# A change to a kernel

A Trainium2 kernel in raw Bass. Each change is traced through the code before it is run; then its result is given, and at the end why.

## The inputs

From the reference program:

~~~python
D_MODEL = 1024
BATCH = 1
SEQ = 256
DEPTH = 2
HEAD_DIM = 64
N_MIX_HEADS = D_MODEL // HEAD_DIM
CONV_WIDTH = D_MODEL // 4
CONV_GROUPS = CONV_WIDTH // HEAD_DIM
RET_HEADS = (N_MIX_HEADS - CONV_GROUPS) // 2
MOBA_HEADS = N_MIX_HEADS - CONV_GROUPS - RET_HEADS
RET_WIDTH = RET_HEADS * HEAD_DIM
MOBA_WIDTH = MOBA_HEADS * HEAD_DIM
IN_COLS = 4 * RET_WIDTH + 3 * MOBA_WIDTH + 3 * CONV_WIDTH
CONV_K = 3
RET_CHUNK = 128
MOBA_BLOCK = 256
MOBA_TOPK = 3
MOBA_Q_CHUNK = 16
REL_BUCKETS = 32
REL_MAX_DIST = 128
ROPE_BASE = 10000.0
D_FF = 256 * ((8 * D_MODEL // 3 + 255) // 256)
DN_ALPHA = (2.0 * DEPTH) ** 0.25
DN_BETA = (8.0 * DEPTH) ** -0.25
LN_EPS = 1e-5
F32 = jnp.float32
CTX_LEN = 256
GRID_W = 64
N_Q_HEADS = 8
N_KV_HEADS = 2
GQA_GROUP = N_Q_HEADS // N_KV_HEADS
Q_WIDTH = N_Q_HEADS * HEAD_DIM
KV_WIDTH = N_KV_HEADS * HEAD_DIM
CONV_WIDTH_2 = D_MODEL - Q_WIDTH
CONV_KERNEL = 31
IN_COLS_2 = Q_WIDTH + 2 * KV_WIDTH + 2 * CONV_WIDTH_2
Q_BLOCK = 128
def setup_inputs(seed=0):
    out = dict(first_inputs(seed))
    for name, value in second_inputs(seed + 1).items():
        if name != "x":
            out[name + "_2"] = value
    return out
def setup_inputs(seed=0):
    import zlib
    import numpy as np
    out = dict(_drawn_inputs(seed))
    spreads = {}
    factors = {'rel_bias': 3.522,
     'q_gain_2': 8.0,
     'k_gain_2': 8.0,
     'conv_b_2': 3.861,
     'ln_g_2': 4.602,
     'ln_b_2': 5.14,
     'beta_attn_2': 5.265,
     'beta_conv_2': 5.383,
     'final_g_2': 2.825}
    for name, (base, spread) in spreads.items():
        noise = np.random.default_rng([zlib.crc32(name.encode()), seed]).standard_normal(out[name].shape)
        drawn = base * np.exp(spread * noise) if base else spread * noise
        out[name] = __import__('jax').numpy.asarray(drawn.astype(out[name].dtype))
    for name, factor in factors.items():
        out[name] = (out[name] * factor).astype(out[name].dtype)
    return out
~~~

## The kernel

This version passes the check below. Parts that the changes do not touch are left out, as marked.

~~~python
from contextlib import ExitStack
import concourse.bass as bass
import numpy as np
from concourse import mybir
F32 = mybir.dt.float32
I32 = mybir.dt.int32
U32 = mybir.dt.uint32
ALU = mybir.AluOpType
ACT = mybir.ActivationFunctionType
AX = mybir.AxisListType.X
P = 128
D = 1024
S = 256
TT = S // P
DK = D // P
L = 2
HD = 64
# ... lines 18 to 21 left out
FT = FF // P
# ... lines 23 to 26 left out
QH, KVH = 8, 2
QW, KVW = QH * HD, KVH * HD
CW2, TAPS2 = 512, 31
HALO = TAPS2 // 2
QKV2 = QW + 2 * KVW
RMS_EPS = 1e-6
EH, EK, TOPK = 8, 128, 16
PICKS = EH * TOPK
N_EXP = EK * EK
LOW = -3.0e38
RING = 8
RING2 = 16
WS = 4
# ... lines 40 to 44 left out
class Groups:
    def __init__(self):
        self.n, self.at = 0, {}
    def mark(self, *name):
        self.n += 1
        self.at[name] = self.n
        return 1
    def of(self, *name):
        return self.at[name]
class Banks:
    def __init__(self, pe, banks):
        self.pe, self.banks, self.i, self.read_out = pe, banks, 0, {}
    def take(self, sem, value):
        b = self.banks[self.i % len(self.banks)]
# ... lines 59 to 64 stand in the diff
        self.read_out[b] = (sem, value)
class Count:
    def __init__(self):
        self.n, self.reg, self.per = 0, 0, 0
    def next(self, step=1):
# ... lines 70 to 79 left out
def program(nc, A, out):
    with ExitStack() as ctx:
        sems, named = [], {}
        def sem(name):
            sems.append(ctx.enter_context(nc.semaphore(name)))
            return sems[-1]
        def sbuf(name, shape, dt=F32, at=None):
            named[name] = named.get(name, 0) + 1
            name += f"_{named[name]}" if named[name] > 1 else ""
            return (at or ctx).enter_context(nc.sbuf_tensor(name, shape, dt))
# ... lines 90 to 94 left out
        inputs_loaded = sem("inputs_loaded")
        rows_loaded = sem("rows_loaded")
        late_rows_loaded = sem("late_rows_loaded")
        weights_loaded = [sem(f"weights_loaded{i}") for i in range(WS)]
        stored = sem("stored")
        groups_done = sem("groups_done")
# ... lines 101 to 105 left out
        stat_ready = sem("stat_ready")
        root_ready = sem("root_ready")
        norm_ready = sem("norm_ready")
        xT_ready = sem("xT_ready")
        cols_ready = sem("cols_ready")
        proj_ready = sem("proj_ready")
        conv_in_ready = sem("conv_in_ready")
        rot_ready = sem("rot_ready")
        qkT_ready = sem("qkT_ready")
# ... lines 115 to 117 left out
        ret_ready = sem("ret_ready")
        attn_ready = sem("attn_ready")
# ... lines 120 to 126 stand in the diff
        catT_ready = sem("catT_ready")
        mix_read = sem("mix_read")
        h_ready = sem("h_ready")
# ... lines 130 to 138 left out
        picks_ready = sem("picks_ready")
        idx_copied = sem("idx_copied")
        gather_issued = sem("gather_issued")
        rows_used = sem("rows_used")
        dots_ready = sem("dots_ready")
        gelu_ready = sem("gelu_ready")
        coef_ready = sem("coef_ready")
        def phase_end():
            nc.all_engine_barrier(sems_to_clear=range(sems[0].num, sems[-1].num + 1))
# ... lines 148 to 153 stand in the diff
        flip = C[:, C_FLIP:C_FLIP + P]
        iota16 = C[:, C_IOTA:C_IOTA + TOPK]
# ... lines 156 to 158 left out
        X = sbuf("X", [P, TT, D])
        W = sbuf("W", [P, WS, WCOL])
        XT = sbuf("XT", [P, DK, S])
        CT = sbuf("CT", [P, DK, S])
        ROWS = sbuf("ROWS", [P, RING, D])
# ... lines 164 to 170 stand in the diff
        DOT = sbuf("DOT", [P, TT, PICKS])
        DOTS = sbuf("DOTS", [P, RING2])
        SC = sbuf("SC", [P, 16])
# ... lines 174 to 176 left out
        COEF = sbuf("COEF", [P, TT, PICKS])
        BASE = sbuf("BASE", [P, 1])
        KTC = sbuf("KTC", [P, L, KVH, S])
        VC = sbuf("VC", [P, L, TT, KVW])
        st = sbuf("st", [P, 2, 20])
        rt = sbuf("rt", [P, 2, 20])
        ri = sbuf("ri", [P, 2, 20])
        PS = ctx.enter_context(nc.psum_tensor("PS", [P, 8, 512], F32))
# ... lines 185 to 188 left out
        def wview(name, l):
            return A[name].rearrange("l (k p) n -> l p k n", p=P)[l]
        def wslot(s, k, n):
            return W[:, s, 0:k * n].rearrange("p (k n) -> p k n", k=k)
        def dve_chain(dve):
            count = Count()
            def link(ins):
                ins.then_inc(dve_step, 1)
                dve.wait_ge(dve_step, count.next())
            link.count = count
            return link
        def transposes(pe, banks, groups, name, src, n_k, sem_, base, width=P):
            for j in range(0, n_k, 2):
                b = banks.take(sem_, base + j // 2 + 1)
                for k in range(j, min(j + 2, n_k)):
                    for t in range(TT):
                        o = ((k - j) * TT + t) * P
                        ins = nc.tensor.transpose(PS[:, b, o:o + P], src(t, k), ident)
                ins.then_inc(groups_done, groups.mark(name, j // 2))
                groups.at[name, j // 2, "bank"] = b
        def matmul_rows(pe, b, cols, lhs, rhs, n_k, start=True, stop=True):
            for k in range(n_k):
                ins = nc.tensor.matmul(PS[:, b, cols[0]:cols[1]], lhs(k), rhs(k),
                                       start=start and k == 0, stop=stop and k == n_k - 1)
            return ins
        def weights_in(pe, chunk):
            pe.wait_ge(weights_loaded[chunk % WS], 16 * (chunk // WS + 1))
        BESIDE = (lambda k: ROWS[:, k, :], row_landed, RING)
        ALONE = (lambda k: W[:, k // 4, (k % 4) * D:(k % 4 + 1) * D], row_landed2, RING2)
        def gather_rows(pool, ring, table, src, n0, n=PICKS):
# ... lines 219 to 245 left out
        def sum_round(dve, ring, acc, coef, n, before):
            slot, landed, size = ring
            for k in range(size):
                dve.wait_ge(landed[k], (n + before) * 16 + 16)
                dve.wait_ge(rows_used, n * size + size + k)
                nc.vector.scalar_tensor_tensor(acc, slot(k), coef(k), acc, ALU.mult, ALU.add).then_inc(rows_used, 1)
        NPIECE = 6 * D // 512
        def mod_sp(sp, l, w0, slot_used, xt_used=None):
# ... lines 254 to 320 left out
                def _(sp):
                    sp.dma_start(SCR[0:8, :], A["c_2"].rearrange("o (k p) -> (o k) p", p=P)).then_inc(inputs_loaded, 16)
                    sp.dma_start(SCR[8:16, :], A["c_ctx_2"].rearrange("(k p) -> k p", p=P)).then_inc(inputs_loaded, 16)
                    sp.dma_start(C[:], A["consts"]).then_inc(consts_loaded, 16)
                    sp.dma_start(REL[0:REL_BUCKETS, :], A["rel_bias"]).then_inc(inputs_loaded, 16)
                    sp.dma_start(BUCK[:], A["buckets"]).then_inc(inputs_loaded, 16)
                    sp.dma_start(X[:], x_dram).then_inc(rows_loaded, 16)
                    mod_sp(sp, 0, 0, lambda c: groups.of("mod", c - WS))
                    sp.wait_ge(rows_loaded, 16)
# ... lines 330 to 350 left out
                def _(dve):
                    link = dve_chain(dve)
                    link(nc.vector.memset(ONE[:], 1.0))
                    link(nc.vector.memset(REL[REL_BUCKETS:REL_BUCKETS + 1, :], 1.0))
                    link(nc.vector.memset(eps[:, 0:1], LN_EPS))
                    nc.vector.memset(eps[:, 1:2], RMS_EPS)
                    nc.vector.memset(BASE[:], 0.0)
                    dve.wait_ge(groups_done, groups.of("sc"))
                    nc.vector.tensor_copy(SC[:], PS[:, 0, 0:16]).then_inc(cols_ready, 1)
                @block.gpsimd
                def _(pool):
                    mod_pool(pool, 0, 0)
# ... lines 363 to 403 left out
        CHUNKS2 = [("w_in_2", 0, 512), ("w_in_2", 512, 256), ("w_in_2", 768, 512), ("w_in_2", 1280, 512),
                   ("w_o_2", 0, 512), ("w_o_2", 512, 512), ("peer_wq_2", 0, 512), ("peer_wq_2", 512, 512)]
        CONV_STEP = 12
# ... lines 407 to 413 stand in the diff
            nc.tensor.transpose(PS[:, b, 136:152], B["MODR"][:], ident[0:16, 0:16]).then_inc(
                groups_done, groups.mark("cols"))
            pe.wait_ge(norm_ready, TT)
            transposes(pe, banks, groups, "xT", lambda t, k: CT_tok(B)[:, t, k * P:(k + 1) * P], DK, xT_ready, 0)
            pe.wait_ge(xT_ready, 4)
            for c, (o, n) in enumerate(((0, 512), (512, 256))):
                weights_in(pe, c)
                for t in range(TT):
                    b = banks.take(proj_ready, c * TT + t + 1)
                    matmul_rows(pe, b, (0, n), lambda k: XT[:, k, t * P:(t + 1) * P],
                                lambda k: wslot(c, DK, n)[:, k, :], DK).then_inc(
                        groups_done, groups.mark("proj", c, t))
                    groups.at["proj", c, t, "bank"] = b
            for j in range(8):
# ... lines 428 to 431 left out
                matmul_rows(pe, b, (0, S), lambda k: wslot(c, DK, 512)[:, k, (j % 4) * P:(j % 4 + 1) * P],
                            lambda k: XT[:, k, :], DK).then_inc(groups_done, groups.mark("u", j))
                groups.at["u", j, "bank"] = b
            pe.wait_ge(rot_ready, 1)
            transposes(pe, banks, groups, "qk", lambda t, k: B["QR"][:, t, k * P:(k + 1) * P], 6, qkT_ready, 0)
# ... lines 437 to 442 stand in the diff
                    q0 = HD * (h % 2)
                    b = banks.take(probs_ready, i + 1)
                    nc.tensor.matmul(PS[:, b, 0:nk], B["QT"][q0:q0 + HD, h // 2, t * P:(t + 1) * P],
# ... lines 446 to 453 stand in the diff
                            ins = nc.tensor.transpose(PS[:, b, j * P:(j + 1) * P], B["U"][:, j, t * P:(t + 1) * P], ident)
                        ins.then_inc(groups_done, groups.mark("convT", t))
                        groups.at["convT", t, "bank"] = b
                if 2 <= i < n + 2:
# ... lines 458 to 462 left out
                    ins.then_inc(groups_done, groups.mark("pT", j))
# ... lines 464 to 500 left out
            for t in range(TT):
# ... lines 502 to 521 left out
                for g in range(4):
# ... lines 523 to 529 left out
                    ins.then_inc(groups_done, groups.mark("ps", t, g))
                    groups.at["ps", t, g, "bank"] = b
# ... lines 532 to 553 stand in the diff
            for i in range(3):
                sp.dma_start(B["ROW"][i], m[:, (2 + i) * D:(3 + i) * D].to_broadcast([P, D])).then_inc(inputs_loaded, 16)
            for c in range(4, 8):
# ... lines 557 to 559 left out
                sp.dma_start(wslot(c % WS, DK, n), wview(name, l)[:, :, o:o + n]).then_inc(weights_loaded[c % WS], 16)
            sp.wait_ge(rot_ready, 1)
# ... lines 562 to 564 left out
        def root(act, n, i, scale, e):
            act.wait_ge(stat_ready, i + 1)
            nc.scalar.activation(rt[:, i % 2, 0:n], st[:, i % 2, 0:n], ACT.Sqrt, bias=eps[:, e:e + 1],
                                 scale=scale).then_inc(root_ready, 1)
        def stream_act(act, groups, B, l, latent):
# ... lines 570 to 592 left out
            for j in range(3):
                b = bank("qk", j)
                if j < 2:
                    nc.scalar.copy(B["QT"][:, 2 * j:2 * j + 2, :].rearrange("p k s -> p (k s)"), PS[:, b, :]
                                   ).then_inc(qkT_ready, 1)
                else:
                    nc.scalar.copy(B["KT"][:, :, nk - S:nk], PS[:, b, :].rearrange("p (k s) -> p k s", k=KVH)
# ... lines 600 to 605 stand in the diff
                    act.wait_ge(act_in_ready, 1)
                    nc.scalar.activation(B["Y"], B["Y"], ACT.Silu).then_inc(act_out_ready, 1)
                if i < n:
# ... lines 609 to 611 left out
                    nc.scalar.activation(B["PR"][:, i % 2, 0:nk], PS[:, groups.at["score", i, "bank"], 0:nk], ACT.Exp,
                                         bias=B["NMAX"][:, i:i + 1], accum_out=B["SUM"][:, 0, i:i + 1]
# ... lines 614 to 634 left out
            for t in range(TT):
# ... lines 636 to 645 left out
                for g in range(4):
                    b = bank("ps", t, g)
                    dst = B["SC"][t].rearrange("p (h c k) -> p h c k", c=2, k=EK)[:, (g // 2) * 4:(g // 2) * 4 + 4, g % 2, :]
                    nc.scalar.copy(dst, PS[:, b, :].rearrange("p (h k) -> p h k", h=4)).then_inc(score_read, 1)
# ... lines 650 to 669 stand in the diff
                ins.then_inc(stat_ready, 1)
                cur["stat"] += 1
            def inverse(i, n):
                dve.wait_ge(root_ready, i + 1)
                link(nc.vector.reciprocal(ri[:, i % 2, 0:n], rt[:, i % 2, 0:n]))
                return ri[:, i % 2]
# ... lines 676 to 687 left out
            for t in range(TT):
                nc.vector.tensor_scalar(CT_tok(B)[:, t, :], SRC[:, t, :], r[:, t:t + 1], None, ALU.mult).then_inc(norm_ready, 1)
            dve.wait_ge(groups_done, groups.of("cols"))
# ... lines 691 to 697 stand in the diff
            link(nc.vector.memset(B["PAD"][:, :, HALO + S:S + 2 * HALO], 0.0))
            dve.wait_ge(proj_ready, 4)
            q = B["PROJ"][:, :, 0:640].rearrange("p t (h d) -> p t h d", h=10)
            sq = B["QR"][:, :, 0:640].rearrange("p t (h d) -> p t h d", h=10)
# ... lines 702 to 709 left out
            if latent:
                cos, sin = angles(C_COS2), angles(C_SIN2)
                for a, b in ((0, 8), (8, 10)):
                    src = B["PROJ"][:, :, a * HD:b * HD].rearrange("p t (h d) -> p t h d", h=b - a)
# ... lines 714 to 742 left out
            nc.vector.tensor_tensor(B["PAD"][:, :, HALO:HALO + S], B["U"][:, 0:4, :], B["U"][:, 4:8, :], ALU.mult).then_inc(pad_ready, 1)
# ... lines 744 to 749 left out
                        ins = nc.vector.tensor_scalar(B["U"][:, j, :], B["PAD"][:, j, 0:S], tap, B["COLC"][:, j, TAPS2:TAPS2 + 1], ALU.mult, ALU.add)
                    else:
                        ins = nc.vector.scalar_tensor_tensor(B["U"][:, j, :], B["PAD"][:, j, k:k + S], tap, B["U"][:, j, :], ALU.mult, ALU.add)
# ... lines 753 to 811 left out
                link(nc.vector.scalar_tensor_tensor(H[:, t, :], SRC[:, t, :], r[:, 0:1], B["ROW"][2], ALU.mult, ALU.mult))
                nc.vector.tensor_tensor(H[:, t, :], H[:, t, :], B["ROW"][1], ALU.add).then_inc(h_ready, 1)
# ... lines 814 to 826 left out
            def search_keys(t, h0, h1):
                dve.wait_ge(score_read, 4 * t + h1 // 2)
                best(B["TV"], B["TI"], B["SC"][t].rearrange("p (g k) -> p g k", k=EK), range(2 * h0, 2 * h1))
                link(nc.vector.tensor_copy(B["TF"][:, 2 * h0:2 * h1, :], B["TI"][:, 2 * h0:2 * h1, :]))
            def search_pairs(t, h0, h1):
# ... lines 832 to 850 left out
                nc.vector.tensor_scalar(IDX[:, t, picks], B["EI"][:, 0, picks], BASE[:, 0:1], None, ALU.add).then_inc(picks_ready, 1)
# ... lines 852 to 855 left out
            def softmax_tail(t):
                dve.wait_ge(act_out_ready, 2 + t)
                ei = B["EI"][:, 2 + t, :].rearrange("p (h k) -> p h k", h=EH)
                link(nc.vector.tensor_reduce(B["SUM"][:, 0, 0:EH], ei, AX, ALU.add))
# ... lines 860 to 866 stand in the diff
            with nc.Block() as block:
                groups = Groups()
                @block.tensor
                def _(pe):
                    banks = stream_pe(pe, groups, B, False)
                    mod_pe(pe, banks, groups, len(CHUNKS2))
                @block.sync
                def _(sp):
                    sp.dma_start(CX[:], ctx_dram).then_inc(consts_loaded, 16)
                    stream_sp(sp, groups, B, 0, 1)
                    sp.wait_ge(merged_ready, 4)
                    sp.dma_start(cx_dram, CX[:].rearrange("p t d -> p (t d)")).then_inc(stored, 16)
                    used = {8: ("mix", 0, 1), 9: ("mix", 1, 1), 10: ("pq", 1, 0), 11: ("pq", 1, 1)}
                    mod_sp(sp, 1, len(CHUNKS2), lambda c: groups.of(*used[c]) if c in used else groups.of("mod", c - len(CHUNKS2) - WS),
                           lambda: groups.of("pq", TT - 1, 1))
# ... lines 882 to 888 stand in the diff
                        softmax_act(act, B, t)
# ... lines 890 to 896 stand in the diff
                    for t in range(TT):
# ... lines 898 to 904 stand in the diff
            PROJ = sbuf("PROJ1", [P, TT, QKV1], at=ph)
# ... lines 906 to 911 left out
            COLS = sbuf("COLS", [P, 3 * FT + 6], at=ph)
            ALPHAI = sbuf("ALPHAI", [P, P], at=ph)
            NM = sbuf("NM1", [P, 2 * MOBA_H], at=ph)
            SUM = sbuf("SUM1", [P, 2, 2 * MOBA_H], at=ph)
# ... lines 916 to 937 left out
            V_ROUNDS = PICKS // RING
            with nc.Fori(0, L) as l:
                with nc.Block() as block:
# ... lines 941 to 1074 left out
                    def _(sp):
# ... lines 1076 to 1116 left out
                        with sp.Fori(0, (PAIRS - 3) // 2) as it:
# ... lines 1118 to 1120 left out
                            load_down(it * 2 + 3, 1)
                            sp.wait_ge(groups_done, it * per + groups.of("up", 2, 1))
# ... lines 1123 to 1128 stand in the diff
                            act.wait_ge(groups_done, groups.of(*name))
                            return groups.at[name + ("bank",)]
                        for j in range(DK // 2):
                            b = bank("xT", j)
                            nc.scalar.copy(XT[:, 2 * j:2 * j + 2, :].rearrange("p k s -> p (k s)"), PS[:, b, :]).then_inc(xT_ready, 1)
                        for c, (o, n) in enumerate(PROJ_CH):
                            for t in range(TT):
                                b = bank("proj", c, t)
                                nc.scalar.copy(PROJ[:, t, o:o + n], PS[:, b, 0:n]).then_inc(proj_ready, 1)
# ... lines 1138 to 1185 left out
                    def _(dve):
# ... lines 1187 to 1342 left out
                        with dve.Fori(0, (PAIRS - 3) // 2) as it:
                            link.count.enter(it, 4)
                            hidden(2, 0, it * 2 + 2, it * 2, it * per, 2, it * 3 + 2)
# ... lines 1346 to 1353 stand in the diff
                    @block.gpsimd
                    def _(pool):
                        idx = IDX[:].rearrange("p t n -> p (t n)")
# ... lines 1357 to 1469 stand in the diff
                        for h in (0, EH // 2):
                            search_keys(0, h, h + EH // 2)
                            search_pairs(0, h, h + EH // 2)
                        link(nc.vector.memset(ACC[:], 0.0))
                        def dot_rounds(t, first, n):
                            with dve.Fori(first, first + n) as e:
# ... lines 1476 to 1504 stand in the diff
                            for i in range(2):
                                pool.wait_ge(picks_ready, 2 * t + i + 1)
# ... lines 1507 to 1510 left out
        with ExitStack() as ph:
            FG = sbuf("FG", [P, D], at=ph)
            with nc.Block() as block:
                @block.sync
                def _(sp):
                    sp.dma_start(FG[:], A["final_g_2"].rearrange("(o n) -> o n", o=1).to_broadcast([P, D])).then_inc(rows_loaded, 16)
                    for t in range(TT):
                        sp.wait_ge(norm_ready, t + 1)
                        sp.dma_start(out_dram[:, t, :], X[:, t, :]).then_inc(stored, 16)
                    sp.wait_ge(stored, 16 * TT)
                @block.scalar
                def _(act):
                    root(act, TT, 0, 1.0 / D, 1)
# ... lines 1524 to 1547 left out
    for c0, table in ((C_COS1, np.cos(ang1.astype(np.float64))), (C_SIN1, np.sin(ang1.astype(np.float64))),
                      (C_COS2, np.cos(ang2.astype(np.float64))), (C_SIN2, np.sin(ang2.astype(np.float64)))):
# ... lines 1550 to 1587 left out
~~~

## The check

Each version is built for the chip and then run in the instruction-level simulator with its race detector on. The run must end, and the outputs must be finite and agree with the reference within bounds. A version can fail by a data race, a semaphore race, a deadlock, NaN or inf, wrong values, a read of memory that it has not written, or a refusal by the build. The simulator fills memory that was never written with NaN and refuses most reads of bytes that still belong to an earlier tile. The race detector takes semaphore waits and drains, with what follows from them, as order. Queue order serves between TensorE's matmuls and transposes, except in the row-tile case below; on another engine it does not order a compute instruction's write after an earlier compute instruction's read, whatever the distance. It also counts as data races, when nothing orders them, two engines on one PSUM bank and 32-partition quadrant, reads included; two matmuls from different row tiles of one tiling mode into one bank and quadrant; and two Pool instructions in which different Q7 cores both read or both write the same 16 partitions, the cores being counted from each operand's start partition. A wait on an engine's compute instruction covers its earlier compute instructions. Most reads of SBUF or PSUM bytes last written under another tensor's name are refused, padding included.

## Change 1, to the kernel above

~~~diff
--- before.py
+++ after.py
@@ -59,6 +59,13 @@
         self.i += 1
         self.hold(b, sem, value)
         return b
+    def in_turn(self):
+        n = len(self.banks)
+        return [self.banks[(self.i + j) % n] for j in range(n)]
+    def leave_out(self, b):
+        self.banks, self.i = [x for x in self.in_turn() if x != b], 0
+    def put_back(self, b):
+        self.banks, self.i = [b] + self.in_turn(), 0
     def hold(self, b, sem, value):
         if b in self.read_out:
             self.pe.wait_ge(*self.read_out[b])
@@ -120,7 +127,8 @@
         conv_ready = sem("conv_ready")
         conv_read = sem("conv_read")
         pad_ready = sem("pad_ready")
-        pool_step = sem("pool_step")
+        diag_ready = sem("diag_ready")
+        keys_loaded = sem("keys_loaded")
         act_in_ready = sem("act_in_ready")
         act_out_ready = sem("act_out_ready")
         merged_ready = sem("merged_ready")
@@ -148,6 +156,7 @@
         mod_dram = nc.dram_tensor("mod_dram", (L, 2, 6 * D), F32, kind="Internal").ap()
         rel_dram = nc.dram_tensor("rel_dram", (MOBA_H, 2 * S - 1), F32, kind="Internal")
         bias_dram = nc.dram_tensor("bias_dram", (P, MOBA_H * 3 * P), F32, kind="Internal").ap()
+        cs_dram = nc.dram_tensor("cs_dram", (L, P, D), F32, kind="Internal").ap()
         cx_dram = nc.dram_tensor("cx_dram", (P, TT * D), F32, kind="Internal").ap()
         C = sbuf("C", [P, C_END])
         ident = C[:, C_ID:C_ID + P]
@@ -164,7 +173,6 @@
         H = sbuf("H", [P, TT, D])
         ACC = sbuf("ACC", [P, TT, D])
         PROD = sbuf("PROD", [P, D])
-        G2ROW = XT[:].rearrange("p k s -> p (k s)")[:, 0:D]
         IDX = sbuf("IDX", [P, TT, PICKS], I32)
         IDXS = sbuf("IDXS", [P, 2, RING2], I32)
         WGT = sbuf("WGT", [P, TT, PICKS])
@@ -407,7 +415,7 @@
         def stream_pe(pe, groups, B, latent):
             banks = Banks(pe, [0, 1, 2, 3, 4, 5])
             nk = 2 * S if latent else S
-            pe.wait_ge(rows_loaded, 16 * 6)
+            pe.wait_ge(rows_loaded, 16 * 5)
             b = banks.take(cols_ready, 1)
             for j in range(CW2 // P):
                 nc.tensor.transpose(PS[:, b, j * 34:j * 34 + 34], B["COLR"][:, j * P:(j + 1) * P], ident[0:34, 0:34])
@@ -437,6 +445,8 @@
             pe.wait_ge(qkT_ready, 3)
             n = TT * QH
             nb = nk // P
+            banks.leave_out(5)
+            banks.hold(5, conv_ready, 2)
             for i in range(n + 3):
                 if i < n:
                     t, h = divmod(i, QH)
@@ -446,8 +456,16 @@
                                      B["KT"][q0:q0 + HD, h // (QH // KVH), 0:nk], start=True, stop=True
                                      ).then_inc(groups_done, groups.mark("score", i))
                     groups.at["score", i, "bank"] = b
+                for k in range(3 * i, min(3 * i + 3, TAPS2)):
+                    pe.wait_ge(diag_ready, k + 1)
+                    if k == 0:
+                        pe.wait_ge(pad_ready, 1)
+                    ins = nc.tensor.matmul(PS[:, 5, 0:S], diag(k), B["PAD"][:, 3, k:k + S], start=k == 0, stop=k == TAPS2 - 1)
+                    if k == TAPS2 - 1:
+                        ins.then_inc(groups_done, groups.mark("conv"))
                 if i == CONV_STEP:
                     pe.wait_ge(conv_ready, 2)
+                    banks.put_back(5)
                     for t in range(TT):
                         b = banks.take(conv_read, t + 1)
                         for j in range(CW2 // P):
@@ -532,22 +550,19 @@
             return banks
         def CT_tok(B):
             return CT[:].rearrange("p k s -> p (k s)").rearrange("p (t d) -> p t d", t=TT)
-        def stream_rows(act, B, l, who):
-            m = mod_dram[l][who:who + 1]
-            act.dma_start(B["MODR"][:], m[:, 0:2 * D].rearrange("o (k p) -> (o k) p", p=P)).then_inc(rows_loaded, 16)
-            act.dma_start(B["COLR"][0:TAPS2, :], A["conv_w_2"][l]).then_inc(rows_loaded, 16)
-            for i, name in enumerate(("conv_b_2", "beta_attn_2", "beta_conv_2")):
-                act.dma_start(B["COLR"][TAPS2 + i:TAPS2 + i + 1, :], A[name].rearrange("(o l) n -> l o n", o=1)[l]
-                              ).then_inc(rows_loaded, 16)
-            act.dma_start(B["GAIN"][:, 0, :], A["q_gain_2"].rearrange("(o l) n -> l o n", o=1)[l].to_broadcast([P, HD])
-                          ).then_inc(rows_loaded, 16)
         def stream_sp(sp, groups, B, l, who):
             m = mod_dram[l][who:who + 1]
+            sp.dma_start(B["MODR"][:], m[:, 0:2 * D].rearrange("o (k p) -> (o k) p", p=P)).then_inc(rows_loaded, 16)
+            sp.dma_start(B["COLR"][0:TAPS2, :], A["conv_w_2"][l]).then_inc(rows_loaded, 16)
+            for i, name in enumerate(("conv_b_2", "beta_attn_2", "beta_conv_2")):
+                sp.dma_start(B["COLR"][TAPS2 + i:TAPS2 + i + 1, :], A[name].rearrange("(o l) n -> l o n", o=1)[l]
+                             ).then_inc(rows_loaded, 16)
             for c in range(4):
                 name, o, n = CHUNKS2[c]
                 sp.dma_start(wslot(c, DK, n), wview(name, l)[:, :, o:o + n]).then_inc(weights_loaded[c], 16)
-            sp.dma_start(B["GAIN"][:, 1, :], A["k_gain_2"].rearrange("(o l) n -> l o n", o=1)[l].to_broadcast([P, HD])
-                         ).then_inc(inputs_loaded, 16)
+            for i, name in enumerate(("q_gain_2", "k_gain_2")):
+                sp.dma_start(B["GAIN"][:, i, :], A[name].rearrange("(o l) n -> l o n", o=1)[l].to_broadcast([P, HD])
+                             ).then_inc(inputs_loaded, 16)
             for i, name in enumerate(("ln_g_2", "ln_b_2")):
                 sp.dma_start(B["LNR"][:, i, :], A[name].rearrange("(o l) n -> l o n", o=1)[l].to_broadcast([P, CW2])
                              ).then_inc(inputs_loaded, 16)
@@ -600,6 +615,9 @@
                                    ).then_inc(qkT_ready, 1)
             n = TT * QH
             for i in range(n + 2):
+                if i == CONV_STEP - 1:
+                    act.wait_ge(groups_done, groups.of("conv"))
+                    nc.scalar.activation(B["U"][:, 3, :], PS[:, 5, 0:S], ACT.Identity, bias=B["COLC"][:, 3, TAPS2:TAPS2 + 1]).then_inc(conv_ready, 1)
                 if i == CONV_STEP + 1:
                     root(act, TT, 2, 1.0, 0)
                 if i == n:
@@ -650,20 +668,15 @@
         def softmax_act(act, B, t):
             act.wait_ge(act_in_ready, 2 + t)
             nc.scalar.activation(B["EI"][:, 2 + t, :], B["EI"][:, 2 + t, :], ACT.Exp).then_inc(act_out_ready, 1)
-        def stream_pool(pool, B):
-            pool.wait_ge(pad_ready, 1)
-            out = B["U"][:, 3, :]
+        def diag(k):
+            side = (CT if k < 16 else XT)[:].rearrange("p k s -> p (k s)")
+            return side[:, (k % 16) * P:(k % 16 + 1) * P]
+        def stream_pool(pool, groups, B):
+            pool.wait_ge(cols_ready, 1)
             for k in range(TAPS2):
-                tap, src = B["COLC"][:, 3, k:k + 1], B["PAD"][:, 3, k:k + S]
-                if k == 0:
-                    nc.gpsimd.tensor_scalar(out, src, tap, B["COLC"][:, 3, TAPS2:TAPS2 + 1], ALU.mult, ALU.add).then_inc(pool_step, 1)
-                    continue
-                prod = PROD[:, (k % 2) * S:(k % 2 + 1) * S]
-                nc.gpsimd.tensor_scalar(prod, src, tap, None, ALU.mult).then_inc(pool_step, 1)
-                pool.wait_ge(pool_step, 2 * k)
-                nc.gpsimd.tensor_tensor(out, out, prod, ALU.add).then_inc(pool_step, 1)
-            pool.wait_ge(pool_step, 2 * TAPS2 - 1)
-            pool.sem_inc(conv_ready, 1)
+                if k in (0, 16):
+                    pool.wait_ge(groups_done, groups.of(*{0: ("xT", DK // 2 - 1), 16: ("u", 7)}[k]))
+                nc.gpsimd.tensor_scalar(diag(k), ident, B["COLC"][:, 3, k:k + 1], None, ALU.mult).then_inc(diag_ready, 1)
         def stream_dve(dve, link, groups, B, SRC, l, latent):
             cur = {"stat": 0}
             def statistic(ins):
@@ -691,7 +704,7 @@
             nc.vector.tensor_copy(B["MODC"][:, 0:8], PS[:, 0, 136:144])
             nc.vector.tensor_scalar(B["MODC"][:, 8:16], PS[:, 0, 144:152], 1.0, None, ALU.add)
             nc.vector.tensor_copy(B["COLC"][:].rearrange("p j n -> p (j n)"), PS[:, 0, 0:136]).then_inc(cols_ready, 1)
-            dve.wait_ge(inputs_loaded, 16 * 6)
+            dve.wait_ge(inputs_loaded, 16 * 7)
             link(nc.vector.tensor_scalar(B["ROW"][2], B["ROW"][2], 1.0, None, ALU.add))
             link(nc.vector.tensor_scalar(B["GAIN"][:, 0, :], B["GAIN"][:, 0, :], HD ** -0.5, None, ALU.mult))
             nc.vector.memset(B["PAD"][:, :, 0:HALO], 0.0)
@@ -860,7 +873,7 @@
                 link(nc.vector.reciprocal(B["SUM"][:, 1, 0:EH], B["SUM"][:, 0, 0:EH]))
                 link(nc.vector.tensor_tensor(WGT[:, t, :].rearrange("p (h k) -> p h k", h=EH), ei,
                                              B["SUM"][:, 1, 0:EH].rearrange("p (h o) -> p h o", o=1).to_broadcast([P, EH, TOPK]), ALU.mult))
-            return search_keys, search_pairs, softmax_tail
+            return search_keys, search_pairs, softmax_tail, statistic, inverse
         with ExitStack() as ph:
             B = stream_buffers(ph, False)
             CX = sbuf("CX", [P, TT, D], at=ph)
@@ -882,7 +895,6 @@
                     sp.wait_ge(stored, 16)
                 @block.scalar
                 def _(act):
-                    stream_rows(act, B, 0, 1)
                     stream_act(act, groups, B, 0, False)
                     mod_act(act, groups, 16 * (NPIECE // 2))
                     for t in range(TT):
@@ -890,7 +902,7 @@
                 @block.vector
                 def _(dve):
                     dve.wait_ge(consts_loaded, 16)
-                    search_keys, search_pairs, softmax_tail = stream_dve(dve, dve_chain(dve), groups, B, CX, 0, False)
+                    search_keys, search_pairs, softmax_tail, _, _ = stream_dve(dve, dve_chain(dve), groups, B, CX, 0, False)
                     for t in range(TT):
                         search_keys(t, 0, EH)
                         search_pairs(t, 0, EH)
@@ -898,7 +910,7 @@
                         softmax_tail(t)
                 @block.gpsimd
                 def _(pool):
-                    stream_pool(pool, B)
+                    stream_pool(pool, groups, B)
                     mod_pool(pool, 1, 16 * (NPIECE // 2))
             phase_end()
         with ExitStack() as ph:
@@ -1123,6 +1135,9 @@
                             load_up(it * 2 + 4, 0)
                             sp.wait_ge(groups_done, it * per + groups.of("down", 2))
                             load_down(it * 2 + 4, 0)
+                        sp.wait_ge(rows_used, RING + 2 * PICKS)
+                        sp.dma_start(cs_dram[l], PROD[:]).then_inc(stored, 16)
+                        sp.wait_ge(stored, 16)
                     @block.scalar
                     def _(act):
                         def bank(*name):
@@ -1346,8 +1361,6 @@
                             hidden(3, 1, it * 2 + 3, it * 2, it * per, 1, it * 3 + 4)
                         link.count.leave((PAIRS - 3) // 2)
                         hidden(PAIRS - 1, 0, None, 0, 0, 2, 14)
-                        dve.wait_ge(rows_used, RING + 2 * PICKS)
-                        nc.vector.tensor_copy(ACC[:].rearrange("p t d -> p (t d)")[:, bass.ts(l, D)], PROD[:])
                         dve.wait_ge(groups_done, groups.of("down", PAIRS - 1))
                         dve.wait_ge(rows_loaded, 32)
                         norm(lambda t, n: PS[:, 4 + 2 * t + n, :], 2, D)
@@ -1357,113 +1370,112 @@
                         for i, table in enumerate(("peer_u_2", "peer_v_2")):
                             gather_rows(pool, BESIDE, table, lambda e: idx[:, bass.ds(l * PICKS + e * RING, RING)], i * PICKS)
                 phase_end()
-        with ExitStack() as ph:
-            CX = sbuf("CXK", [P, TT, D], at=ph)
-            GATE = sbuf("GATEK", [P, D], at=ph)
-            MODR = sbuf("MODRK", [16, P], at=ph)
-            MODC = sbuf("MODCK", [P, 16], at=ph)
-            GAIN = sbuf("GAINK", [P, 1, HD], at=ph)
-            KV = sbuf("KV", [P, TT, 2 * KVW], at=ph)
-            KD = sbuf("KD", [P, TT, KVH, 2, HD], at=ph)
-            XN = CT[:].rearrange("p k s -> p (k s)").rearrange("p (t d) -> p t d", t=TT)
-            with nc.Block() as block:
-                groups = Groups()
-                @block.tensor
-                def _(pe):
-                    banks = Banks(pe, list(range(8)))
-                    pe.wait_ge(inputs_loaded, 16)
-                    b = banks.take(cols_ready, 1)
-                    nc.tensor.transpose(PS[:, b, 0:16], MODR[:], ident[0:16, 0:16]).then_inc(groups_done, groups.mark("cols"))
-                    pe.wait_ge(norm_ready, TT)
-                    transposes(pe, banks, groups, "xT", lambda t, k: XN[:, t, k * P:(k + 1) * P], DK, xT_ready, 0)
-                    pe.wait_ge(xT_ready, 4)
-                    weights_in(pe, 0)
-                    for t in range(TT):
-                        b = banks.take(proj_ready, t + 1)
-                        matmul_rows(pe, b, (0, 2 * KVW), lambda k: XT[:, k, t * P:(t + 1) * P],
-                                    lambda k: wslot(0, DK, 2 * KVW)[:, k, :], DK).then_inc(groups_done, groups.mark("proj", t))
-                        groups.at["proj", t, "bank"] = b
-                    pe.wait_ge(rot_ready, 1)
-                    transposes(pe, banks, groups, "kT", lambda t, k: KD[:, t, k].rearrange("p c d -> p (c d)"), KVH, qkT_ready, 0)
-                @block.sync
-                def _(sp):
-                    sp.dma_start(CX[:].rearrange("p t d -> p (t d)"), cx_dram).then_inc(rows_loaded, 16)
-                    sp.dma_start(GATE[:], mod_dram[0, 1:2, 5 * D:6 * D].to_broadcast([P, D])).then_inc(rows_loaded, 16)
-                    sp.dma_start(GAIN[:, 0, :], A["k_gain_2"][1:2, :].to_broadcast([P, HD])).then_inc(rows_loaded, 16)
-                    sp.dma_start(MODR[:], mod_dram[1, 1:2, 0:2 * D].rearrange("o (k p) -> (o k) p", p=P)).then_inc(inputs_loaded, 16)
-                    sp.dma_start(wslot(0, DK, 2 * KVW), wview("w_in_2", 1)[:, :, QW:QKV2]).then_inc(weights_loaded[0], 16)
-                @block.scalar
-                def _(act):
-                    root(act, TT, 0, 1.0 / D, 1)
-                    act.wait_ge(cols_ready, 1)
-                    for j in range(DK // 2):
-                        act.wait_ge(groups_done, groups.of("xT", j))
-                        for k in range(2):
-                            ins = nc.scalar.activation(XT[:, 2 * j + k, :], PS[:, groups.at["xT", j, "bank"], k * S:(k + 1) * S], ACT.Identity,
-                                                       bias=MODC[:, 2 * j + k:2 * j + k + 1], scale=MODC[:, 8 + 2 * j + k:9 + 2 * j + k])
-                        ins.then_inc(xT_ready, 1)
-                    for t in range(TT):
-                        act.wait_ge(groups_done, groups.of("proj", t))
-                        nc.scalar.copy(KV[:, t, :], PS[:, groups.at["proj", t, "bank"], 0:2 * KVW]).then_inc(proj_ready, 1)
-                    root(act, TT * KVH, 1, 1.0 / HD, 1)
-                    act.wait_ge(groups_done, groups.of("kT", 0))
-                    nc.scalar.copy(KTC[:, 1], PS[:, groups.at["kT", 0, "bank"], :].rearrange("p (k s) -> p k s", k=KVH)).then_inc(qkT_ready, 1)
-                @block.vector
-                def _(dve):
-                    link = dve_chain(dve)
-                    dve.wait_ge(rows_loaded, 16 * 3)
-                    link(nc.vector.tensor_tensor(ACC[:], ACC[:], GATE[:].rearrange("p (o d) -> p o d", o=1).to_broadcast([P, TT, D]), ALU.mult))
-                    link(nc.vector.tensor_tensor(CX[:], CX[:], ACC[:], ALU.add))
-                    for t in range(TT):
-                        ins = nc.vector.tensor_tensor_reduce(PROD[:], CX[:, t, :], CX[:, t, :], 1.0, 0.0, ALU.mult, ALU.add, st[:, 0, t:t + 1])
-                        if t == 0:
-                            link(ins)
-                    ins.then_inc(stat_ready, 1)
-                    dve.wait_ge(groups_done, groups.of("cols"))
-                    nc.vector.tensor_copy(MODC[:, 0:8], PS[:, 0, 0:8])
-                    nc.vector.tensor_scalar(MODC[:, 8:16], PS[:, 0, 8:16], 1.0, None, ALU.add).then_inc(cols_ready, 1)
-                    dve.wait_ge(root_ready, 1)
-                    link(nc.vector.reciprocal(ri[:, 0, 0:TT], rt[:, 0, 0:TT]))
-                    for t in range(TT):
-                        nc.vector.tensor_scalar(XN[:, t, :], CX[:, t, :], ri[:, 0, t:t + 1], None, ALU.mult).then_inc(norm_ready, 1)
-                    dve.wait_ge(proj_ready, TT)
-                    nc.vector.tensor_copy(VC[:, 1], KV[:, :, KVW:2 * KVW])
-                    k4 = KV[:, :, 0:KVW].rearrange("p t (h d) -> p t h d", h=KVH)
-                    sq = PROD[:, 0:TT * KVW].rearrange("p (t h d) -> p t h d", t=TT, h=KVH)
-                    link(nc.vector.tensor_tensor(sq, k4, k4, ALU.mult))
-                    nc.vector.tensor_reduce(st[:, 1, 0:4].rearrange("p (t h) -> p t h", t=TT), sq, AX, ALU.add).then_inc(stat_ready, 1)
-                    dve.wait_ge(root_ready, 2)
-                    link(nc.vector.reciprocal(ri[:, 1, 0:4], rt[:, 1, 0:4]))
-                    link(nc.vector.tensor_tensor(k4, k4, ri[:, 1, 0:4].rearrange("p (t h o) -> p t h o", t=TT, o=1).to_broadcast([P, TT, KVH, HD]), ALU.mult))
-                    for c in range(2):
-                        ins = nc.vector.tensor_tensor(KD[:, :, :, c, :], k4, GAIN[:].rearrange("p (t o) d -> p t o d", t=1).to_broadcast([P, TT, KVH, HD]), ALU.mult)
-                    ins.then_inc(rot_ready, 1)
-            phase_end()
+        AR = ROWS[:].rearrange("p k d -> p (k d)")
+        KX = AR[:, 0:2 * D].rearrange("p (t d) -> p t d", t=TT)
+        KS = AR[:, 2 * D:4 * D].rearrange("p (t d) -> p t d", t=TT)
+        KGATE = AR[:, 4 * D:5 * D]
+        KVS = AR[:, 5 * D:5 * D + TT * 2 * KVW].rearrange("p (t n) -> p t n", t=TT)
+        KD = AR[:, 6 * D:6 * D + TT * 2 * KVW].rearrange("p (t h c d) -> p t h c d", t=TT, h=KVH, c=2)
+        KW = CT
+        def keys_pe(pe, banks, groups, B):
+            pe.wait_ge(keys_loaded, 16 * 6)
+            b = banks.take(cols_ready, 2)
+            nc.tensor.transpose(PS[:, b, 0:16], B["MODR"][:], ident[0:16, 0:16]).then_inc(groups_done, groups.mark("kcols"))
+            groups.at["kcols", "bank"] = b
+            pe.wait_ge(norm_ready, 2 * TT)
+            transposes(pe, banks, groups, "kxT", lambda t, k: KS[:, t, k * P:(k + 1) * P], DK, xT_ready, 8)
+            pe.wait_ge(xT_ready, 12)
+            for t in range(TT):
+                b = banks.take(proj_ready, 4 + t + 1)
+                matmul_rows(pe, b, (0, 2 * KVW), lambda k: XT[:, k, t * P:(t + 1) * P], lambda k: KW[:, k, :], DK).then_inc(
+                    groups_done, groups.mark("kproj", t))
+                groups.at["kproj", t, "bank"] = b
+            pe.wait_ge(rot_ready, 2)
+            transposes(pe, banks, groups, "kT", lambda t, k: KD[:, t, k].rearrange("p c d -> p (c d)"), KVH, qkT_ready, 3)
+        def keys_sp(sp, B):
+            sp.wait_ge(picks_ready, 2 * TT)
+            for dst, src in ((KX, cx_dram.rearrange("p (t d) -> p t d", t=TT)), (KS, cs_dram.rearrange("t p d -> p t d")),
+                             (KGATE, mod_dram[0, 1:2, 5 * D:6 * D].to_broadcast([P, D])),
+                             (B["GAIN"][:, 1, :], A["k_gain_2"][1:2, :].to_broadcast([P, HD])),
+                             (B["MODR"][:], mod_dram[1, 1:2, 0:2 * D].rearrange("o (k p) -> (o k) p", p=P)),
+                             (KW[:], wview("w_in_2", 1)[:, :, QW:QKV2])):
+                sp.dma_start(dst, src).then_inc(keys_loaded, 16)
+        def keys_act(act, groups, B):
+            root(act, TT, 7, 1.0 / D, 1)
+            act.wait_ge(cols_ready, 2)
+            for j in range(DK // 2):
+                act.wait_ge(groups_done, groups.of("kxT", j))
+                for k in range(2):
+                    ins = nc.scalar.activation(XT[:, 2 * j + k, :], PS[:, groups.at["kxT", j, "bank"], k * S:(k + 1) * S], ACT.Identity,
+                                               bias=B["MODC"][:, 2 * j + k:2 * j + k + 1], scale=B["MODC"][:, 8 + 2 * j + k:9 + 2 * j + k])
+                ins.then_inc(xT_ready, 1)
+            for t in range(TT):
+                act.wait_ge(groups_done, groups.of("kproj", t))
+                nc.scalar.copy(KVS[:, t, :], PS[:, groups.at["kproj", t, "bank"], 0:2 * KVW]).then_inc(proj_ready, 1)
+            root(act, TT * KVH, 8, 1.0 / HD, 1)
+            act.wait_ge(groups_done, groups.of("kT", 0))
+            nc.scalar.copy(KTC[:, 1], PS[:, groups.at["kT", 0, "bank"], :].rearrange("p (k s) -> p k s", k=KVH)).then_inc(qkT_ready, 1)
+        def keys_dve(dve, link, groups, B, statistic, inverse, step):
+            k4 = KVS[:, :, 0:KVW].rearrange("p t (h d) -> p t h d", h=KVH)
+            if step == 0:
+                dve.wait_ge(keys_loaded, 16 * 6)
+                link(nc.vector.tensor_tensor(KS, KS, KGATE.rearrange("p (o d) -> p o d", o=1).to_broadcast([P, TT, D]), ALU.mult))
+                link(nc.vector.tensor_tensor(KX, KX, KS, ALU.add))
+                for t in range(TT):
+                    ins = nc.vector.tensor_tensor_reduce(PROD[:], KX[:, t, :], KX[:, t, :], 1.0, 0.0, ALU.mult, ALU.add, st[:, 1, t:t + 1])
+                    if t == 0:
+                        link(ins)
+                statistic(ins)
+            elif step == 1:
+                r = inverse(7, TT)
+                for t in range(TT):
+                    nc.vector.tensor_scalar(KS[:, t, :], KX[:, t, :], r[:, t:t + 1], None, ALU.mult).then_inc(norm_ready, 1)
+                dve.wait_ge(groups_done, groups.of("kcols"))
+                b = groups.at["kcols", "bank"]
+                nc.vector.tensor_copy(B["MODC"][:, 0:8], PS[:, b, 0:8])
+                nc.vector.tensor_scalar(B["MODC"][:, 8:16], PS[:, b, 8:16], 1.0, None, ALU.add).then_inc(cols_ready, 1)
+            elif step == 2:
+                dve.wait_ge(proj_ready, 4 + TT)
+                nc.vector.tensor_copy(VC[:, 1], KVS[:, :, KVW:2 * KVW])
+                sq = PROD[:, 0:TT * KVW].rearrange("p (t h d) -> p t h d", t=TT, h=KVH)
+                link(nc.vector.tensor_tensor(sq, k4, k4, ALU.mult))
+                statistic(nc.vector.tensor_reduce(st[:, 0, 0:4].rearrange("p (t h) -> p t h", t=TT), sq, AX, ALU.add))
+            else:
+                r = inverse(8, TT * KVH)
+                link(nc.vector.tensor_tensor(k4, k4, r[:, 0:4].rearrange("p (t h o) -> p t h o", t=TT, o=1).to_broadcast([P, TT, KVH, HD]), ALU.mult))
+                for c in range(2):
+                    ins = nc.vector.tensor_tensor(KD[:, :, :, c, :], k4, B["GAIN"][:, 1:2, :].rearrange("p (t o) d -> p t o d", t=1).to_broadcast([P, TT, KVH, HD]), ALU.mult)
+                ins.then_inc(rot_ready, 1)
         with ExitStack() as ph:
             B = stream_buffers(ph, True)
-            with nc.Fori(0, L) as l:
+            for l in range(L):
                 with nc.Block() as block:
                     groups = Groups()
                     @block.tensor
                     def _(pe):
-                        stream_pe(pe, groups, B, True)
+                        banks = stream_pe(pe, groups, B, True)
+                        if l == 0:
+                            keys_pe(pe, banks, groups, B)
                     @block.sync
                     def _(sp):
                         stream_sp(sp, groups, B, l, 0)
-                        sp.wait_ge(groups_done, groups.of("pq", TT - 1, 1))
-                        sp.dma_start(G2ROW, mod_dram[l][0:1, 5 * D:6 * D].to_broadcast([P, D])).then_inc(rows_loaded, 16)
+                        sp.wait_ge(h_ready, TT)
+                        sp.dma_start(B["ROW"][2], mod_dram[l][0:1, 5 * D:6 * D].to_broadcast([P, D])).then_inc(rows_loaded, 16)
+                        if l == 0:
+                            keys_sp(sp, B)
                     @block.scalar
                     def _(act):
-                        stream_rows(act, B, l, 0)
                         stream_act(act, groups, B, l, True)
                         for t in range(TT):
                             softmax_act(act, B, t)
+                            if l == 0 and t == 1:
+                                keys_act(act, groups, B)
                             act.wait_ge(dots_ready, t + 1)
                             nc.scalar.activation(DOT[:, t, :], DOT[:, t, :], ACT.Gelu).then_inc(gelu_ready, 1)
                     @block.vector
                     def _(dve):
                         link = dve_chain(dve)
-                        search_keys, search_pairs, softmax_tail = stream_dve(dve, link, groups, B, X, l, True)
+                        search_keys, search_pairs, softmax_tail, statistic, inverse = stream_dve(dve, link, groups, B, X, l, True)
                         dve.sem_inc(rows_used, RING2)
                         rounds = PICKS // RING2
                         before = l * 2 * TT * rounds
@@ -1476,29 +1488,37 @@
                                 link.count.enter(e - first, 1)
                                 dot_round(dve, ALONE, H[:, t, :], DOT[:, t, bass.ts(e, RING2)], e + 2 * t * rounds, before, link)
                             link.count.leave(n)
+                        def sum_rounds(t, first, n):
+                            with dve.Fori(first, first + n) as e:
+                                sum_round(dve, ALONE, ACC[:, t, :], lambda k: COEF[:, t, bass.ds(e * RING2 + k, 1)], e + (2 * t + 1) * rounds, before)
+                        between = {(0, 0): [lambda: search_keys(1, 0, EH // 2), lambda: search_pairs(1, 0, EH // 2)],
+                                   (0, 1): [lambda: search_keys(1, EH // 2, EH), lambda: search_pairs(1, EH // 2, EH)]}
+                        if l == 0:
+                            between[1, 0] = [lambda: keys_dve(dve, link, groups, B, statistic, inverse, 0),
+                                             lambda: keys_dve(dve, link, groups, B, statistic, inverse, 1)]
+                            between[1, 1] = [lambda: keys_dve(dve, link, groups, B, statistic, inverse, 2),
+                                             lambda: keys_dve(dve, link, groups, B, statistic, inverse, 3)]
                         for t in range(TT):
-                            if t == 0:
-                                for i, h in enumerate((0, EH // 2)):
-                                    dot_rounds(t, 4 * i, 2)
-                                    search_keys(1, h, h + EH // 2)
-                                    dot_rounds(t, 4 * i + 2, 2)
-                                    search_pairs(1, h, h + EH // 2)
-                            else:
-                                dot_rounds(t, 0, rounds)
-                            dve.sem_inc(dots_ready, 1)
-                            softmax_tail(t)
-                            dve.wait_ge(gelu_ready, t + 1)
-                            link(nc.vector.tensor_tensor(COEF[:, t, :], DOT[:, t, :], WGT[:, t, :], ALU.mult))
-                            with dve.Fori(0, rounds) as e:
-                                sum_round(dve, ALONE, ACC[:, t, :], lambda k: COEF[:, t, bass.ds(e * RING2 + k, 1)], e + (2 * t + 1) * rounds, before)
+                            for table, some_rounds in enumerate((dot_rounds, sum_rounds)):
+                                if table == 1:
+                                    dve.sem_inc(dots_ready, 1)
+                                    softmax_tail(t)
+                                    dve.wait_ge(gelu_ready, t + 1)
+                                    link(nc.vector.tensor_tensor(COEF[:, t, :], DOT[:, t, :], WGT[:, t, :], ALU.mult))
+                                done = 0
+                                for step in between.get((t, table), []):
+                                    some_rounds(t, done, 2)
+                                    done += 2
+                                    step()
+                                some_rounds(t, done, rounds - done)
                             dve.wait_ge(rows_used, RING2 + 2 * (t + 1) * PICKS)
-                            dve.wait_ge(rows_loaded, 16 * 7)
-                            link(nc.vector.tensor_tensor(ACC[:, t, :], ACC[:, t, :], G2ROW, ALU.mult))
+                            dve.wait_ge(rows_loaded, 16 * 6)
+                            link(nc.vector.tensor_tensor(ACC[:, t, :], ACC[:, t, :], B["ROW"][2], ALU.mult))
                             link(nc.vector.tensor_tensor(X[:, t, :], X[:, t, :], ACC[:, t, :], ALU.add))
-                        link(nc.vector.tensor_scalar(BASE[:], BASE[:], float(N_EXP), None, ALU.add))
+                        nc.vector.tensor_scalar(BASE[:], BASE[:], float(N_EXP), None, ALU.add)
                     @block.gpsimd
                     def _(pool):
-                        stream_pool(pool, B)
+                        stream_pool(pool, groups, B)
                         pool.wait_ge(groups_done, groups.of("pq", TT - 1, 1))
                         half = PICKS // 2
                         for t in range(TT):
~~~

### Trace

1. Hunks in diff order.
- `Banks` gains `in_turn`, `leave_out`, `put_back`.
- `pool_step` goes; `diag_ready` and `keys_loaded` come.
- `cs_dram` [L, P, D] is added, and `G2ROW` (a view of XT) goes.
- `stream_pe` waits for `rows_loaded` 80 instead of 96, reserves bank 5, and runs 31 conv matmuls there against diagonals in CT and XT.
- `stream_rows` is folded into `stream_sp`; both GAIN rows move to `inputs_loaded`, now 16 * 7.
- ACT evacuates the conv from bank 5 into `B["U"][:, 3, :]`.
- Pool builds the diagonals instead of the taps.
- `stream_dve` also returns `statistic` and `inverse`.
- The first stream's per-layer PROD goes to `cs_dram` by DMA instead of to ACC by a DVE copy.
- The separate key phase becomes `keys_pe/sp/act/dve`, held in ROWS, CT and XT, inside layer 0 of the latent loop.
- That loop becomes a Python loop, and the gather rounds are interleaved with the key steps by `between`.

2. Do the bank helpers lose a bank? `leave_out(5)` leaves five banks in turn, and `hold(5, conv_ready, 2)` first waits for bank 5's previous reader. `put_back(5)` sets `[5] + in_turn()`, and the next `take` of 5 waits for `conv_ready` 2. Scores and transposes never use bank 5 between the two calls, so ACT's read of it meets no PE write.

3. Are the diagonals ordered? k = 0..15 go to CT columns 0..2047, after `("xT", 3)`, when PE has finished reading CT. k = 16..30 go to XT columns 0..1919, after `("u", 7)`, the last projection read of XT. PE waits for `diag_ready` k + 1 before each matmul. COLC is covered by `cols_ready` 1. The operands are [128, 128] in SBUF with an SBUF pointer scalar, and all start at partition 0, so the Q7 core split matches.

4. Does the conv loop complete? At i = 0 PE runs k = 0, 1, 2; at i = 5, k = 15, 16, 17; at i = 10, k = 30 alone, which marks `"conv"`. ACT at i = 11 waits for that mark, writes U and adds 1 to `conv_ready`. PE at i = 12 waits for 2, the other increment being the DVE's. U[:, 3, :] was read for PAD before `pad_ready`, which PE awaited at k = 0, so ACT's overwrite follows that read. No cycle appears among these lines.

5. Load counts. `rows_loaded`: MODR 1 + COLR taps 1 + three rows = 5, giving 80. `inputs_loaded`: GAIN 2 + LNR 2 + ROW 3 = 7, giving 112. The late gate row makes `rows_loaded` 96, the value awaited as `16 * 6`. It goes to `B["ROW"][2]` after `h_ready` TT, behind the last printed reads of ROW[2] and ROW[1].

6. `cs_dram`. SP waits for `rows_used` RING + 2 * PICKS, stores PROD, and waits for `stored` 16. Both layers are written before the barrier, and `keys_sp` reads them as "t p d -> p t d". This is consistent.

7. Key operands. KX is 0..2D, KS 2D..4D, KGATE 4D..5D, KVS 5D..5D+512, KD 6D..6D+512, all inside 8 * D of ROWS. KW is [128, 8, 256], and QW..QKV2 is 256 columns, so the shapes agree. The loads wait for `picks_ready` 4, after both searches. Whether other `B` buffers lie in ROWS is in left-out lines.

8. Next, cross-engine order for l = 0, t = 1. ACT's program is:
- `softmax_act(act, B, 1)`
- the whole of `keys_act(act, groups, B)`
- `act.wait_ge(dots_ready, 2)`
- the Gelu, `.then_inc(gelu_ready, 1)`

DVE's program for t = 1 is:
- table 0: two dot rounds, key step 0, two dot rounds, key step 1, four dot rounds
- table 1: `dve.sem_inc(dots_ready, 1)`, `softmax_tail(1)`, `dve.wait_ge(gelu_ready, t + 1)`, that is 2, then the COEF product
- two sum rounds, key step 2, two sum rounds, key step 3

Can ACT reach its Gelu before the DVE reaches step 2?

9. Walk it through.
- Step 0 calls `statistic`, the eighth, matching `root(act, TT, 7, ...)`, which waits for `stat_ready` 8.
- Step 1 takes `inverse(7, TT)`, raises `norm_ready`, reads kcols and brings `cols_ready` to 2.
- ACT fills XT from the four kxT groups, and PE multiplies and marks `("kproj", 0)` and `("kproj", 1)`. ACT copies KVS, taking `proj_ready` to 6.
- ACT's next line is `root(act, TT * KVH, 8, 1.0 / HD, 1)`, whose first line is `act.wait_ge(stat_ready, 9)`.

The ninth increment comes from the `statistic` call in key step 2. That step is in `between[1, 1]`, table 1, after `dve.wait_ge(gelu_ready, 2)`.

10. Could `gelu_ready` be 2 already? Its printed increment is once per t in ACT's loop. The t = 0 Gelu gave 1, and the t = 1 Gelu stands below `keys_act`. ACT's program is sequential and cannot pass its own wait. So ACT waits for `stat_ready` 9 from the DVE, and the DVE waits for `gelu_ready` 2 from ACT.

Could a different statistic count in the left-out part of `stream_dve` release `root` 8? Even then ACT waits for `groups.of("kT", 0)`. PE issues that group after `rot_ready` 2, which `ins.then_inc(rot_ready, 1)` raises in key step 3, again behind the same `gelu_ready` wait. The cycle closes by a second path.

11. Remaining places. In step 0 the t = 1 `tensor_tensor_reduce` into PROD is not linked, and dot rounds follow on the DVE. If `dot_round` writes PROD, nothing printed orders those two writes. Its body is left out, so this stays a possibility. The last BASE update has lost its link; its next reader is in another block and nothing printed later in this block reads it. `keys_pe` only waits for what step 1 and step 3 give, so it joins the hang at `rot_ready` 2.

12. Weighing. The convolution on TensorE, the load counts and the key buffers hold on the printed lines. The cycle between `keys_act` and the DVE's `gelu_ready` wait depends on no timing: every schedule reaches it in layer 0 at t = 1. The PROD overlap is only possible and rests on unseen lines. The forecast is a hang, with ACT at `stat_ready` 9, DVE at `gelu_ready` 2 and PE at `rot_ready` 2.

Verdict before the run: it deadlocks (chance of passing: 3 in 100).

### Result

The version deadlocked.

~~~text
DeadlockException: Deadlock detected!
simulate(): machine quiescent with 10 timeline(s) still parked — deadlock:
  Core 0: DVE waits for ACT, ACT waits for DVE.
  The program has branches, so an instruction said to be still to come may never run.
  Core 0: DVE is stuck at I-7349 (TensorTensor, kernel.py:1507): gelu_ready (Sem183) is 1 and must be >= 2. ACT I-5724 (Activation, kernel.py:1474) would add 1, but comes 3 instructions after I-5720, where ACT is stuck; 2 more instructions would add to it.
  Core 0: ACT is stuck at I-5720 (Activation, kernel.py:582): stat_ready (Sem142) is 8 and must be >= 9. DVE I-7544 (TensorReduce, kernel.py:1442) would add 1, but comes 56 instructions after I-7349, where DVE is stuck; 8 more instructions would add to it.
  Core 0: PL is stuck at I-14169 (FusedRegOps, just before kernel.py:231): rows_used (Sem181) is 400 and must be >= 401. DVE I-7364 (TensorScalarPtr, kernel.py:259) would add 1, but comes 6 instructions after I-7349, where DVE is stuck; 176 more instructions would add to it.
  Core 0: PE is stuck at I-5448 (EventSemaphore, just before kernel.py:214): rot_ready (Sem149)
~~~

## Trying a fix

Steps 9 and 10 found it: ACT holds at stat_ready 8 of 9, DVE at gelu_ready 1 of 2; PL's rows_used 400 of 401 follows. The tail of keys_act belongs after the Gelu. A wait also closes step 11's possible PROD overlap.

~~~diff
--- before.py
+++ after.py
@@ -1413,4 +1413,5 @@
                 act.wait_ge(groups_done, groups.of("kproj", t))
                 nc.scalar.copy(KVS[:, t, :], PS[:, groups.at["kproj", t, "bank"], 0:2 * KVW]).then_inc(proj_ready, 1)
+        def keys_act_last(act, groups):
             root(act, TT * KVH, 8, 1.0 / HD, 1)
             act.wait_ge(groups_done, groups.of("kT", 0))
@@ -1427,4 +1428,5 @@
                         link(ins)
                 statistic(ins)
+                dve.wait_ge(stat_ready, 8)
             elif step == 1:
                 r = inverse(7, TT)
@@ -1473,4 +1475,6 @@
                             act.wait_ge(dots_ready, t + 1)
                             nc.scalar.activation(DOT[:, t, :], DOT[:, t, :], ACT.Gelu).then_inc(gelu_ready, 1)
+                            if l == 0 and t == 1:
+                                keys_act_last(act, groups)
                     @block.vector
                     def _(dve):
~~~

ACT now raises gelu_ready to 2 before it waits for stat_ready 9. The DVE can then run steps 2 and 3, root 8 answers inverse(8), and rot_ready 2 frees PE for kT. The added DVE wait asks for 8, which the instruction before it supplies. No count or space changes. The risk is a later fault that the hang hid, such as B buffers sharing ROWS in left-out lines. Chance of passing: 80 in 100.

The patched version passed the check.

The run confirms that root 8 and the kT copy can stand behind the t = 1 Gelu; it was not run on a chip. The split cures the fault and keeps the key steps where the change put them. By the printed waits, listing all four key steps in `between[1, 0]`, with 2 dot rounds before each making 8, would also break the cycle. It would leave a last loop of no rounds and place key step 2's write of PROD behind the unprinted `dot_round`. The `dve.wait_ge(stat_ready, 8)` rests on a guess at the unprinted `dot_round`, and no run tested it alone.

## Why change 1 failed

The deciding rule comes from the code: each engine runs its own program in order, so two waits whose increments lie behind each other never end. Before the change the key work was a block of its own, closed by `phase_end()`, with no Gelu on ACT and no `gelu_ready` wait on the DVE. A chip would hang too (not run): the Trainium skill's page on debugging hangs lists an unsatisfiable set of semaphore waits as a cause.

The trace in hindsight. The forecast was right, by the real cause. Steps 8 to 10 decided it. Two side remarks are false, and neither touches the verdict. Step 1 says that both GAIN rows move to `inputs_loaded`, but the `k_gain_2` row was counted there before, so only the `q_gain_2` row moves. Step 11 says that `keys_pe` only waits for what key steps 1 and 3 give, but it also waits for `keys_loaded` from SP's loads and for `xT_ready` 12 from ACT. The count in step 9 that calls key step 0's `statistic` the eighth rested on left-out lines of `stream_dve`; the message confirms it. Step 11's doubt about the unlinked reduce into PROD rests on the unprinted `dot_round`; the patched version waits there, so its pass does not settle whether the wait was needed. It keeps the unlinked BASE update. Step 7's question about `B` buffers in ROWS is met only by that pass.

To carry over. When work shared by several engines is slotted into existing loops, write each engine's program in order and check that no increment stands behind a wait that itself depends, through any engine, on that increment. Here the part of `keys_act` that needs key steps 2 and 3 has to stand behind the Gelu that the DVE awaits before those steps, or the steps have to come before that wait.
